# A change to a kernel

A Trainium2 kernel in raw Bass. Each change is traced through the code before it is run; then its result is given, and at the end why.

## The inputs

From the reference program:

~~~python
D_MODEL = 1024
BATCH = 1
SEQ = 256
DEPTH = 2
GRID_W = 64
CTX_LEN = 256
D_INNER = 2 * D_MODEL
SSD_WIDTH = D_INNER // 2
SSD_HEAD_DIM = 64
SSD_HEADS = SSD_WIDTH // SSD_HEAD_DIM
SSD_GROUPS = 2
SSD_STATE = 128
SSD_TAPS = 5
SSD_CHUNK = 128
CONF_WIDTH = D_INNER // 4
CONF_TAPS = 31
SC_WIDTH = D_INNER // 4
SC_TAPS = 3
D_FF = 2816
N_MOD = 9
MACARON_WEIGHT = 0.5
EPS = 1e-6
GN = SSD_GROUPS * SSD_STATE
XBC_WIDTH = SSD_WIDTH + 2 * GN
SSD_IN = XBC_WIDTH + 2 * SSD_HEADS
IN_WIDTH = SSD_IN + SSD_WIDTH + 2 * CONF_WIDTH + 3 * SC_WIDTH
kernel_name = "hybrid_ssd_conformer_shortconv_dit_block"
_drawn_inputs = setup_inputs
def setup_inputs(seed: int = 0) -> dict:
    key = jax.random.key(seed)
    ks = iter(jax.random.split(key, 32))
    nrm = lambda shape, s: jax.random.normal(next(ks), shape, jnp.float32) * s
    L = DEPTH
    dt0 = jnp.exp(jax.random.uniform(next(ks), (L, 2, SSD_HEADS), jnp.float32, np.log(1e-3), np.log(1e-1)))
    return {
        'x': nrm((BATCH, SEQ, D_MODEL), 1.0),
        'c': nrm((BATCH, D_MODEL), 1.0),
        'ctx': nrm((BATCH, CTX_LEN, D_MODEL), 1.0),
        'c_ctx': nrm((D_MODEL,), 1.0),
        'w_mod': nrm((L, D_MODEL, N_MOD * D_MODEL), D_MODEL ** -0.5),
        'b_mod': nrm((L, N_MOD * D_MODEL), 0.02),
        'norm_pre': 1.0 + nrm((L, 3, D_MODEL), 0.05),
        'norm_post': 1.0 + nrm((L, 3, D_MODEL), 0.05),
        'ffn_w_gate': nrm((L, 2, D_MODEL, D_FF), D_MODEL ** -0.5),
        'ffn_w_up': nrm((L, 2, D_MODEL, D_FF), D_MODEL ** -0.5),
        'ffn_w_down': nrm((L, 2, D_FF, D_MODEL), D_FF ** -0.5),
        'w_in': nrm((L, D_MODEL, IN_WIDTH), D_MODEL ** -0.5),
        'ssd_conv_w': nrm((L, SSD_TAPS, XBC_WIDTH), SSD_TAPS ** -0.5),
        'ssd_conv_b': nrm((L, XBC_WIDTH), 0.02),
        'ssd_dt_bias': dt0 + jnp.log(-jnp.expm1(-dt0)),
        'ssd_a_log': jnp.log(jax.random.uniform(next(ks), (L, 2, SSD_HEADS), jnp.float32, 1.0, 16.0)),
        'ssd_d': 1.0 + nrm((L, SSD_HEADS), 0.1),
        'ssd_norm': 1.0 + nrm((L, SSD_WIDTH), 0.05),
        'conf_conv_w': nrm((L, CONF_TAPS, CONF_WIDTH), CONF_TAPS ** -0.5),
        'conf_conv_b': nrm((L, CONF_WIDTH), 0.02),
        'conf_ln_g': 1.0 + nrm((L, CONF_WIDTH), 0.05),
        'conf_ln_b': nrm((L, CONF_WIDTH), 0.02),
        'sc_conv_w': nrm((L, SC_TAPS, SC_WIDTH), SC_TAPS ** -0.5),
        'sc_conv_b': nrm((L, SC_WIDTH), 0.02),
        'w_out': nrm((L, D_INNER, D_MODEL), D_INNER ** -0.5),
    }
def setup_inputs(seed=0):
    import zlib
    import numpy as np
    out = dict(_drawn_inputs(seed))
    spreads = {}
    factors = {'ssd_conv_b': 7.398,
     'ssd_d': 6.263,
     'ssd_norm': 3.129,
     'conf_conv_b': 8.0,
     'conf_ln_g': 5.852,
     'conf_ln_b': 35.163,
     'sc_conv_b': 7.854,
     'ctx': 4.19}
    for name, (base, spread) in spreads.items():
        noise = np.random.default_rng([zlib.crc32(name.encode()), seed]).standard_normal(out[name].shape)
        drawn = base * np.exp(spread * noise) if base else spread * noise
        out[name] = jnp.asarray(drawn.astype(out[name].dtype))
    for name, factor in factors.items():
        out[name] = (out[name] * factor).astype(out[name].dtype)
    return out
~~~

## The kernel

This version passes the check below. Parts that the changes do not touch are left out, as marked.

~~~python
from contextlib import ExitStack
import concourse.bass as bass
from concourse import mybir
F32 = mybir.dt.float32
F32R = mybir.dt.float32r
ALU = mybir.AluOpType
ACT = mybir.ActivationFunctionType
P = 128
CTX = 256
TOK = 512
TT = TOK // P
GRID = 64
EPS = 1e-6
FULL = (0, TOK)
LATENT = (CTX, TOK - CTX)
class Signal:
    def __init__(self, sem):
        self.sem, self.base, self.count = sem, 0, 0
    def inc(self, n=1):
        self.count += n
        return self.sem
    def at(self, k):
        return k + self.base if not isinstance(k, int) or k > 0 else self.base
    def landed(self, k):
        return 16 * k + self.base
    def own(self, but=0):
        return self.count - but
# ... lines 28 to 36 left out
def panel_src(w, k0, kn, c0):
    return w[k0 * P:(k0 + kn) * P, bass.ds(c0, 2 * P)].rearrange("(k p) n -> p k n", p=P)
def load_panel(K, sp, slot, src, kn):
    sp.dma_start(K.raw[:, slot, 0:kn, :], src).then_inc(K.raw_full[slot].inc(16), 16)
def weight_hi(K, act, panel_k, slot, half, kn, nth):
    act.wait_ge(K.raw_full[slot].sem, K.raw_full[slot].landed(panel_k))
    act.wait_ge(K.half_done.sem, K.half_done.at(nth - 1))
    ins = K.nc.scalar.activation(K.wh[:, half, 0:kn, :], K.raw[:, slot, 0:kn, half * P:half * P + P],
                                 ACT.Copy)
# ... lines 46 to 48 left out
    ins = K.nc.vector.tensor_tensor(K.wl[:, half, 0:kn, :], K.raw[:, slot, 0:kn, half * P:half * P + P],
                                    r32(K.wh[:, half, 0:kn, :]), ALU.subtract)
    ins.then_inc(K.lo_done.inc(), 1)
def weight_hi_parts(K, act, panel_k, slot, half, nth):
    act.wait_ge(K.raw_full[slot].sem, K.raw_full[slot].landed(panel_k))
    act.wait_ge(K.half_done.sem, K.half_done.at(nth - 1))
    for done, k in ((K.hi_first, slice(0, 4)), (K.hi_done, slice(4, 8))):
        ins = K.nc.scalar.activation(K.wh[:, half, k, :], K.raw[:, slot, k, half * P:half * P + P], ACT.Copy)
        ins.then_inc(done.inc(), 1)
def weight_lo_pool(K, pool, slot, half, kn, nth):
    for high, count, done, k in ((K.hi_first, nth - 1, K.lo_first, slice(0, 4)), (K.hi_done, nth + 1, K.lo_pool, slice(4, 8))):
        pool.wait_ge(high.sem, high.at(count))
        ins = K.nc.gpsimd.tensor_tensor(K.wl[:, half, k, :], K.raw[:, slot, k, half * P:half * P + P],
                                        r32(K.wh[:, half, k, :]), ALU.subtract)
        ins.then_inc(done.inc(), 1)
def split_ahead_act(K, act, halves=(0, 1)):
    act.wait_ge(K.raw_full[0].sem, K.raw_full[0].own())
    act.wait_ge(K.half_done.sem, K.half_done.own())
    for half in halves:
        ins = K.nc.scalar.activation(K.wh[:, half, :, :], K.raw[:, 0, :, half * P:half * P + P], ACT.Copy)
        ins.then_inc(K.hi_done.inc(), 1)
def split_ahead_dve(K, dve, halves=(0, 1)):
    for half in halves:
        dve.wait_ge(K.hi_done.sem, K.hi_done.own(1 - half))
        ins = K.nc.vector.tensor_tensor(K.wl[:, half, :, :], K.raw[:, 0, :, half * P:half * P + P],
                                        r32(K.wh[:, half, :, :]), ALU.subtract)
        ins.then_inc(K.lo_done.inc(), 1)
def product_half(K, pe, bank, half, kn, xh, xl, tok, first, last, nth, ready=None, after_k=None, low=None,
                 done="half"):
# ... lines 78 to 87 left out
        ins = K.nc.tensor.matmul(bank[:, 0:tn], K.wl[:, half, k, :], h, start=False, stop=last and k == kn - 1)
# ... lines 89 to 92 left out
def product_first_pair(K, pe, banks, uh, ul, tok):
# ... lines 94 to 97 left out
    for step in range(8 + behind):
        for half, k in ((0, step), (1, step - behind)):
# ... lines 100 to 103 left out
            K.nc.tensor.matmul(bank[:, 0:tn], K.wh[:, half, k, :], h, start=k == 0, stop=False)
            K.nc.tensor.matmul(bank[:, 0:tn], K.wh[:, half, k, :], l, start=False, stop=False)
# ... lines 106 to 114 stand in the diff
    if panel == first and group:
        pe.wait_ge(K.mod_row.sem, K.mod_row.at(group))
    n = panel - first
    row, region = 2 * (n % GROUP_ROWS), n // GROUP_ROWS
    for k in range(8):
        tile = COL * (k % 4)
        cond = K.cond[:, COL - 2 + COL * k - row:2 * COL - 2 + COL * k - row]
        out = K.bank[4][tile:tile + COL, region * 2 * P:(region + 1) * 2 * P]
        ins = K.nc.tensor.matmul(out, cond, raw[:, k, :], start=n == 0 and k < 4, stop=True, skip_group_check=True)
    ins.then_inc(K.mod_mm.inc(), 1)
def mod_rows_dve(K, dve, panel, panels, group):
    dve.wait_ge(K.mod_mm.sem, K.mod_mm.at(panel + 1))
# ... lines 127 to 139 stand in the diff
        turned = K.bank[bank][:, region * 2 * COL:(region + 1) * 2 * COL].rearrange("p (t j s) -> p t j s", t=2, s=2)[:, :, 0:n, :]
        f = q + 2 * region * GROUP_ROWS
        out = K.mod[:, layer, f:f + 2 * n, :].rearrange("p (j t) s -> p t j s", t=2)
        bias = K.par[:, layer, 0, f:f + 2 * n].rearrange("p (j t) -> p t j", t=2)
        for t in range(2):
            ins = K.nc.vector.tensor_tensor(out[:, t], turned[:, t], bias[:, t].unsqueeze(2).to_broadcast([P, n, 2]), ALU.add)
    ins.then_inc(K.mod_evac.inc(), 1)
# ... lines 147 to 149 left out
        ins = K.nc.tensor.matmul(K.bank[5 - s][:, t:t + 1], src[:, a + t * P:a + t * P + P], K.ones[:, 0:1],
                                 start=first and t == 0, stop=last, skip_group_check=True)
    ins.then_inc(K.stat_done[s].inc(), 1)
def pair_sums_dve(K, dve, squares, tok, i, nth):
    a, b = squares[:, 2 * i, 0:tok[1]], squares[:, 2 * i + 1, 0:tok[1]]
    dve.wait_ge(K.square_ready[0].sem, K.square_ready[0].at(8 * nth + 2 * i + 2))
    K.nc.vector.tensor_tensor(a, a, b, ALU.add).then_inc(K.pair_ready[0].inc(), 1)
# ... lines 157 to 163 left out
    ins = K.nc.scalar.activation(K.ms[:, 2 * s:2 * s + n], K.bank[5 - s][:, 0:n], ACT.Sqrt, scale=1.0 / width, bias=K.eps[:, 0:1])
# ... lines 165 to 171 left out
def rstd_pe(K, pe, tn, nth, s, bank_tokens=TOK):
    pe.wait_ge(K.rstd_ready[s].sem, K.rstd_ready[s].at(nth))
    for t in range(tn // P):
        bank, at = K.bank[6 + s + t * P // bank_tokens], t * P % bank_tokens
        ins = K.nc.tensor.matmul(bank[:, at:at + P], K.rstd[:, 2 * s + t:2 * s + t + 1].to_broadcast([P, P]), K.ident[:, :],
                                 start=True, stop=True)
# ... lines 178 to 180 left out
def prenorm_act(K, act, layer, which, tok, un_buf, uh):
    t0 = tok[0]
    for j in range(8):
        un = un_buf[:, j % 2, :]
        act.wait_ge(K.un_ready.sem, K.un_ready.at(j + 1))
        for s, a in streams(tok):
            ins = K.nc.scalar.activation(uh[:, j, t0 + a:t0 + a + CTX], un[:, a:a + CTX], ACT.Identity,
                                         bias=K.mod[:, layer, 24 * which + j, s:s + 1])
        ins.then_inc(K.uh_ready.inc(), 1)
def pre_gain_dve(K, dve, layer, which):
    nc = K.nc
    scale = K.mod[:, layer, 8 * (3 * which + 1):8 * (3 * which + 2), :]
    dve.wait_ge(K.mod_evac.sem, K.mod_evac.own())
    nc.vector.tensor_scalar(K.gain[:, :, :], scale, 1.0, None, ALU.add).then_inc(K.dve_step.inc(), 1)
    dve.wait_ge(K.dve_step.sem, K.dve_step.own())
    g = K.par[:, layer, 0, 72 + 8 * which:80 + 8 * which].unsqueeze(2).to_broadcast([P, 8, 2])
    nc.vector.tensor_tensor(K.gain[:, :, :], K.gain[:, :, :], g, ALU.mult).then_inc(K.dve_step.inc(), 1)
def prenorm_dve(K, dve, layer, which, tok, un_buf, uh, ul):
    t0 = tok[0]
    nc = K.nc
    def normed(j):
        dve.wait_ge(K.ul_ready.sem, K.ul_ready.own())
# ... lines 203 to 216 left out
def post_gain_dve(K, dve, layer, which, weight):
    nc = K.nc
    gate = K.mod[:, layer, 8 * (3 * which + 2):8 * (3 * which + 3), :]
    dve.wait_ge(K.mod_evac.sem, K.mod_evac.own())
    nc.vector.tensor_scalar(K.pgain[:, :, :], gate, weight, None, ALU.mult).then_inc(K.dve_step.inc(), 1)
    dve.wait_ge(K.dve_step.sem, K.dve_step.own())
    g = K.par[:, layer, 0, 96 + 8 * which:104 + 8 * which].unsqueeze(2).to_broadcast([P, 8, 2])
    nc.vector.tensor_tensor(K.pgain[:, :, :], K.pgain[:, :, :], g, ALU.mult).then_inc(K.pgain_ready.inc(), 1)
def post_tile_act(K, act, bank, j, tok, y, part=None, added=0):
# ... lines 226 to 232 left out
        ins = K.nc.scalar.activation(y[:, j, a:a + CTX], bank[:, a - a0:a - a0 + CTX], ACT.Copy, scale=K.pgain[:, j, s:s + 1])
    ins.then_inc(K.y_ready.inc(), 1)
def post_tile_dve(K, dve, at, ready, added):
# ... lines 236 to 239 left out
    total, more = K.sq[:, 0, a:a + n], K.sq[:, 1, a:a + n]
    K.nc.vector.tensor_tensor(total, total, more, ALU.add).then_inc(K.sq_added.inc(), 1)
POOL_TILES = (0, 1, 3, 4, 6)
OWN_TILES = (2, 5, 7)
SQUARE_ORDER = (0, 2, 1, 3, 5, 4, 6, 7)
def residual_tile_dve(K, dve, i, s, a, j, tok, y):
    t0 = tok[0] + a
    own = y[:, j, a:a + CTX]
    if j in POOL_TILES:
        K.nc.vector.tensor_tensor(own, own, K.bank[6 + s][:, 0:CTX], ALU.mult).then_inc(K.yr_ready.inc(), 1)
        return
    n = OWN_TILES.index(j)
    part = K.bank[2 - 2 * i + n // 2][:, n % 2 * CTX:n % 2 * CTX + CTX]
    K.nc.vector.tensor_tensor(part, own, K.bank[6 + s][:, 0:CTX], ALU.mult).then_inc(K.yb_ready.inc(), 1)
    dve.wait_ge(K.yb_ready.sem, K.yb_ready.at(3 * i + n + 1))
    ins = K.nc.vector.tensor_tensor(K.res[:, j, t0:t0 + CTX], K.res[:, j, t0:t0 + CTX], part, ALU.add)
# ... lines 256 to 269 left out
    ins = K.nc.scalar.activation(y[:, j, a:a + CTX], K.res[:, j, t0:t0 + CTX], ACT.Square)
    ins.then_inc(K.square_ready[s].inc(), 1)
def warm_pe(K, n, bank=4):
    for _ in range(n):
        K.nc.tensor.matmul(K.bank[bank][:, 0:2 * P], K.ident[:, :], K.tri[:, :, :].rearrange("p d n -> p (d n)"), start=True, stop=True)
class OutProduct:
    def __init__(self, K, w, parts, order, xh, xl, tok, xtok, y, halves, panels, before, next_norm, gain, mods=0,
                 mod_h=0, mod_layer=0, mod_q=0):
        self.K, self.w, self.parts, self.xh, self.xl, self.tok, self.xtok, self.y = K, w, parts, xh, xl, tok, xtok, y
        self.order = order
        self.halves, self.panels = halves, panels
        self.streams = streams(tok)
        self.sums = [before.get(s, (0, 0, 0))[0] for s in range(2)]
        self.norms = [before.get(s, (0, 0, 0))[1] for s in range(2)]
        self.squares = [before.get(s, (0, 0, 0))[2] for s in range(2)]
# ... lines 285 to 290 stand in the diff
        self.last = [p == max(q for q in range(len(order)) if order[q][0] == order[p][0]) for p in range(len(order))]
    def src(self, p):
        pair, part = self.order[p]
        return panel_src(self.w, self.kstart[part], self.parts[part], 2 * P * pair), self.parts[part]
# ... lines 295 to 302 stand in the diff
                src, kn = following[p + 2 - self.n_panels]
# ... lines 304 to 306 left out
            load_panel(K, sp, p % 2, src, kn)
    def pe(self, pe, bank_free, before, ready):
        K, n = self.K, 0
        ends = self.streams[-1]
        def part(half, i, nth, first, last, after_k=None):
# ... lines 312 to 314 left out
            k0, kn = self.kstart[part_no], self.parts[part_no]
# ... lines 316 to 318 left out
        for p, (pair, part_no) in enumerate(self.order):
            k0 = self.kstart[part_no]
            for half in range(2):
                j = 2 * pair + half
                if pair < 3:
# ... lines 324 to 328 left out
                    product_half(K, pe, K.bank[2 * (pair % 2) + half], half, self.parts[part_no], lambda k: self.xh(k0 + k),
                                 lambda k: self.xl(k0 + k), self.xtok, self.first[p], self.last[p], self.halves + n,
                                 ready.get(n))
# ... lines 332 to 346 stand in the diff
            part(half, 0, nth + half, False, True)
        if len(self.streams) == 2:
            def sums_after(k):
                if k == 4:
                    self.sums_pe(pe, 0)
# ... lines 352 to 356 left out
            if self.mods:
                pe.wait_ge(K.mod_evac.sem, K.mod_evac.own())
# ... lines 359 to 375 left out
        K, (s, a) = self.K, self.streams[i]
# ... lines 377 to 382 left out
        K, (s, a) = self.K, self.streams[i]
# ... lines 384 to 386 left out
    def act(self, act, skip=0):
        K = self.K
        for n in range(2 * self.n_panels + 2):
# ... lines 390 to 396 stand in the diff
                act.wait_ge(K.half_done.sem, K.half_done.at(self.halves + n - 1))
                post_tile_act(K, act, K.bank[2 * (j // 2 % 2) + j % 2], j, self.tok, self.y, None, j - 1 if j >= 2 else 0)
        def tile(i, half):
            last_stream = i == len(self.streams) - 1
            done, count = (K.half_done, self.halves + 2 * self.n_panels - 1 + half) if last_stream else (K.part_done, 1 + half)
            act.wait_ge(done.sem, done.at(count))
# ... lines 403 to 432 left out
    def dve(self, dve, skip=0):
        K = self.K
        for n in range(2 * self.n_panels + 2):
            p, half = n // 2, n % 2
            if skip <= n < 2 * self.n_panels:
                weight_lo(K, dve, p % 2, half, self.parts[self.order[p][1]], self.halves + n)
# ... lines 439 to 456 stand in the diff
            s = self.streams[i][0]
            rstd_dve(K, dve, CTX, self.norms[s] + norm, s)
        def residual(i, begin, end):
            s, a = self.streams[i]
            if begin == 0:
# ... lines 462 to 465 left out
        def pair(i, n):
            s, a = self.streams[i]
            dve.wait_ge(K.square_ready[s].sem, K.square_ready[s].at(self.squares[s] + 2 * n + 2))
            total, more = (self.y[:, j, a:a + CTX] for j in SQUARE_ORDER[2 * n:2 * n + 2])
            K.nc.vector.tensor_tensor(total, total, more, ALU.add).then_inc(K.pair_ready[s].inc(), 1)
# ... lines 471 to 502 left out
def feed_forward(K, layer, which, tok, mod_layer, mod_q, mods_loop, mods_down, following, next_norm):
# ... lines 504 to 506 left out
    w_mod = K.w_mod[mod_layer] if mod_layer is not None else None
    t0, tn = tok
    FT = K.d_ff // P
    pairs = FT // 2
# ... lines 511 to 517 stand in the diff
            hf = under.enter_context(nc.sbuf_tensor("hf" + tag, [P, FT, tn], F32))
        hl = mem.enter_context(nc.sbuf_tensor("hl" + tag, [P, FT, tn], F32R))
        with ExitStack() as up_mem:
# ... lines 521 to 527 stand in the diff
                         lambda dve: post_gain_dve(K, dve, layer, which, 0.5), mods_down, 4 * pairs if mods_loop else 0, mod_layer,
                         mod_q + (4 * pairs if mods_loop else 0))
        store = None if next_norm else Store(K, mem)
        block = mem.enter_context(nc.Block(no_gpsimd_drain=True))
        @block.sync
        def _(sp):
# ... lines 534 to 549 stand in the diff
            out.sp(sp, following)
            if store:
                store.sp(sp)
        @block.tensor
        def _(pe):
            def trip(i, first):
                for half in range(4):
                    if half % 2 == 0:
                        pe.wait_ge((K.silu_done, K.prod_done)[half // 2].sem, (K.silu_done, K.prod_done)[half // 2].at(2 * i))
# ... lines 559 to 570 stand in the diff
                if late and i == 4:
                    late.pe(pe)
# ... lines 573 to 621 left out
        def _(dve):
            prenorm_dve(K, dve, layer, which, tok, sil, uh, ul)
            def product(i, j):
                dve.wait_ge(K.silu_done.sem, K.silu_done.at(2 * i + j + 1))
                dve.wait_ge(K.half_done.sem, K.half_done.at(4 * i + 2 + j + 1))
                ins = nc.vector.tensor_tensor(hf[:, 2 * i + j, :], sil[:, j, 0:tn], K.bank[2 + j][:, 0:tn], ALU.mult)
                ins.then_inc(K.prod_done.inc(), 1)
            def hidden_lo(f):
                dve.wait_ge(K.hh_done.sem, K.hh_done.at(f + 1))
# ... lines 631 to 647 stand in the diff
            for i in range(1, pairs - 1):
                trip(i, False, False)
                if late and i == 5:
                    late.dve(dve)
            trip(pairs - 1, False, True)
# ... lines 653 to 657 left out
class ScanPlan:
    def __init__(self, last):
        self.seqs = (0, 1)
        self.with_y = {0: not last, 1: True}
        self.states = {0: [(0, 0), (1, 0), (1, 1), (0, 1)], 1: [(0, 0), (1, 1)]}
        self.lo_on_dve = tuple(range(SCAN_AT + 1, SCAN_AT + 9))
# ... lines 664 to 668 left out
    def low_parts(self, K, n):
        if n < 2 or n in self.lo_on_dve:
            return self.low_there(K, n), None
        count = n + 1 - len([i for i in range(n + 1) if i < 2 or i in self.lo_on_dve])
        return (K.lo_first.sem, K.lo_first.at(count)), (K.lo_pool.sem, K.lo_pool.at(count))
    def unit(self, n):
# ... lines 675 to 678 left out
        steps, at = [], 0
# ... lines 680 to 686 left out
    def prev(seq, c, d):
        first = c == 0 if d == 0 else c == 1
# ... lines 689 to 705 left out
NH = len(HALVES)
# ... lines 707 to 726 left out
def mix_in(K, M, layer, last, following):
    nc = K.nc
    plan = ScanPlan(last)
    part = LATENT if last else FULL
    p0, pn = part
    steps_per_half = 2 if last else 4
    with ExitStack() as mem:
        def sb(name, shape, dt=F32):
            return mem.enter_context(nc.sbuf_tensor(f"{name}_{layer}", shape, dt))
# ... lines 736 to 741 left out
        with ExitStack() as early:
            def sb_early(name, shape, dt=F32):
                return early.enter_context(nc.sbuf_tensor(f"{name}_{layer}", shape, dt))
# ... lines 745 to 767 left out
        cum_rows = nc.dram_tensor(f"cum_rows_{layer}", [P, P], F32).ap()
# ... lines 769 to 771 left out
        par = K.par[:, layer]
# ... lines 773 to 776 left out
        def _(sp):
            src = K.w_in[layer][:, DT0:DT0 + 32].rearrange("(k p) n -> p k n", p=P)
# ... lines 779 to 781 left out
            for p in range(NH // 2):
                panel = w_in_panel(K, layer, p + 2) if p + 2 < NH // 2 else following[p + 2 - NH // 2]
# ... lines 784 to 1069 left out
        def _(dve):
# ... lines 1071 to 1172 left out
            for n in range(NH + 2):
# ... lines 1174 to 1296 left out
                if n >= 2 and HALVES[n - 2][0] == "xbc":
# ... lines 1298 to 1301 left out
                    for k in (0, 1, 3, 4):
                        if k:
                            ins.then_inc(K.dve_step.inc(), 1)
                            dve.wait_ge(K.dve_step.sem, K.dve_step.own())
# ... lines 1306 to 1310 left out
HEADS, HD, GH = 16, 64, 8
MIX_ORDER = [(0, 1), (1, 1), (0, 0), (1, 0), (2, 0), (2, 1), (3, 0), (3, 1)]
def mix_out(K, M, layer, last, following):
# ... lines 1314 to 1316 left out
    with ExitStack() as mem:
        def sb(name, shape, dt=F32):
            return mem.enter_context(nc.sbuf_tensor(f"{name}_{layer}", shape, dt))
# ... lines 1320 to 1324 left out
        block = mem.enter_context(nc.Block(no_gpsimd_drain=True))
# ... lines 1326 to 1359 left out
        def _(dve):
            def normed(j):
                z = M.xbc[:, j, t0:t0 + tn]
                nc.vector.tensor_tensor(z, z, K.bank[6][:, 0:tn], ALU.mult).then_inc(K.yn_ready.inc(), 1)
# ... lines 1364 to 1386 left out
def mixer(K, layer, last, following):
    nc = K.nc
    M = Kern()
    with ExitStack() as mem:
        def sb(name, shape, dt=F32):
            return mem.enter_context(nc.sbuf_tensor(f"{name}_{layer}", shape, dt))
# ... lines 1393 to 1398 left out
PACKS = 3
def param_rows(K, layer):
    I = K.inputs
    rows = lambda ap: ap.rearrange("(a p) -> a p", p=P)
    return [
# ... lines 1404 to 1410 left out
        (2, 76, rows(I["conf_ln_g"][layer])),
        (2, 80, rows(I["conf_ln_b"][layer])),
        (2, 84, I["sc_conv_w"][layer].rearrange("k (a p) -> (k a) p", p=P)),
        (2, 96, rows(I["sc_conv_b"][layer])),
        (2, 100, rows(I["ssd_norm"][layer])),
# ... lines 1416 to 1424 stand in the diff
        for pack, row, src in param_rows(K, 1):
            sp.dma_start(self.pr[row:row + src.shape[0], pack, :], src).then_inc(K.params_late.inc(16), 16)
        for layer in range(K.layers):
            row = I["ssd_d"][layer].rearrange("(o h) -> o h", o=1).to_broadcast([P, 16])
            sp.dma_start(K.dload[:, layer, :], row).then_inc(K.small_in.inc(16), 16)
            for src, dst in ((I["ssd_dt_bias"], K.dtb), (I["ssd_a_log"], K.alog)):
                row = src[layer].rearrange("(o d) h -> o (d h)", o=1).to_broadcast([P, 32])
                sp.dma_start(dst[:, layer, :], row).then_inc(K.small_in.inc(16), 16)
    def pe(self, pe):
        K = self.K
        pe.wait_ge(K.params_late.sem, K.params_late.at(16 * len(param_rows(K, 1))))
        for n, rows in enumerate(PACK_ROWS):
            ins = K.nc.tensor.transpose(K.bank[5 + n][:, 0:rows], self.pr[0:rows, n, :], K.ident[0:rows, 0:rows])
        ins.then_inc(K.turn.inc(), 1)
    def act(self, act):
        K = self.K
        act.wait_ge(K.turn.sem, K.turn.at(1))
        for n, rows in enumerate(PACK_ROWS):
            ins = K.nc.scalar.activation(K.par[:, 1, n, 0:rows], K.bank[5 + n][:, 0:rows], ACT.Copy)
        ins.then_inc(K.turned.inc(), 1)
    def dve(self, dve):
        K = self.K
        dve.wait_ge(K.small_in.sem, K.small_in.at(16 * 3 * K.layers))
        for half in range(2):
            h = slice(64 * half, 64 * half + 64)
            d = K.dload[h, :, :].rearrange("p l (j two) -> p l two j", two=2)[:, :, half, :]
            K.nc.vector.tensor_copy(K.dskip[h, :, :], d).then_inc(K.small_seen.inc(), 1)
def opening(K, following):
    nc, I = K.nc, K.inputs
    L = K.layers
    with ExitStack() as mem:
        xt = mem.enter_context(nc.sbuf_tensor("xt", [P, TT, 8 * P], F32))
        pr = mem.enter_context(nc.sbuf_tensor("pr", [P, PACKS, P], F32))
        cr = mem.enter_context(nc.sbuf_tensor("cr", [16, P], F32))
        stage = mem.enter_context(nc.sbuf_tensor("stage", [P, 8, 8, 2 * P], F32))
        K.rows = mem.enter_context(nc.sbuf_tensor("mod_rows", [P, 4 * P], F32))
        block = mem.enter_context(nc.Block(no_gpsimd_drain=True))
# ... lines 1462 to 1464 left out
        def _(sp):
            sp.dma_start(cr[0:8, :], I["c_ctx"].rearrange("(a p) -> a p", p=P)).then_inc(K.cond_in.inc(16), 16)
            sp.dma_start(cr[8:16, :], I["c"][0].rearrange("(a p) -> a p", p=P)).then_inc(K.cond_in.inc(16), 16)
            for n in range(8):
                if n == 6:
                    load_panel(K, sp, 0, *following[0])
                src = panel_src(K.w_mod[0], 0, 8, 2 * P * n)
                sp.dma_start(stage[:, n, :, :], src).then_inc(K.stage_full[n].inc(16), 16)
            load_panel(K, sp, 1, *following[1])
        @block.gpsimd
        def _(pool):
            def select(out, pattern, base, mult, op, fill, after):
                pool.wait_ge(K.const_step.sem, after)
                return nc.gpsimd.affine_select(out=out, in_=out, compare_op=op, fill=fill, base=base,
                                               pattern=pattern, channel_multiplier=mult)
            nc.gpsimd.memset(K.ones[:, :], 1.0).then_inc(K.const_step.inc(), 1)
            nc.gpsimd.memset(K.ident[:, :], 0.0).then_inc(K.const_step.inc(), 1)
            nc.gpsimd.memset(K.tri[:, 0, :], 1.0).then_inc(K.const_step.inc(), 1)
            nc.gpsimd.memset(K.tri[:, 1, :], 1.0).then_inc(K.const_step.inc(), 1)
# ... lines 1484 to 1489 stand in the diff
            select(K.fold[:, :], [[-1, COL]], 0, 1, ALU.not_equal, 1.0, n).then_inc(K.fold_step.inc(), 1)
            for tile in range(1, 4):
                pool.wait_ge(K.fold_step.sem, K.fold_step.at(tile))
                nc.gpsimd.affine_select(out=K.fold[:, :], in_=K.fold[:, :], compare_op=ALU.not_equal, fill=1.0, base=-COL * tile,
                                        pattern=[[-1, COL]], channel_multiplier=1).then_inc(K.fold_step.inc(), 1)
            for d, (step, mult) in enumerate((([[1, P]], -1), (line, 1))):
                select(K.tri[:, d, :], step, 0, mult, ALU.is_ge, 0.0, n).then_inc(K.const_step.inc(), 1)
        @block.tensor
        def _(pe):
            def params():
# ... lines 1500 to 1502 left out
                for n in range(PACKS):
                    rows = PACK_ROWS[n]
                    ins = nc.tensor.transpose(K.bank[n][:, 0:rows], pr[0:rows, n, :], K.ident[0:rows, 0:rows])
                    ins.then_inc(K.turn.inc(), 1)
            def mods(first, end):
# ... lines 1508 to 1514 stand in the diff
            mods(0, 2)
# ... lines 1516 to 1537 left out
        def _(act):
            def params():
                for n in range(PACKS):
                    rows = PACK_ROWS[n]
                    act.wait_ge(K.turn.sem, K.turn.at(10 + n))
                    ins = nc.scalar.activation(K.par[:, 0, n, 0:rows], K.bank[n][:, 0:rows], ACT.Copy)
                    ins.then_inc(K.turned.inc(), 1)
            for t in range(TT):
                act.dma_start(xt[:, t, :], x_tiles[t]).then_inc(K.x_in.inc(16), 16)
# ... lines 1547 to 1553 stand in the diff
                act.wait_ge(K.turn.sem, K.turn.at(2 + j))
                nc.scalar.activation(K.res[:, j, :], K.bank[j % 4][:, :], ACT.Copy).then_inc(K.res_tail.inc(), 1)
# ... lines 1556 to 1565 left out
        def _(dve):
# ... lines 1567 to 1578 left out
            dve.wait_ge(K.turned.sem, K.turned.at(PACKS))
# ... lines 1580 to 1582 left out
class Store:
    BANKS = (0, 1, 5, 6)
    def __init__(self, K, mem):
        self.K = K
        self.ot = mem.enter_context(K.nc.sbuf_tensor("ot", [P, 2, 8 * P], F32))
    def pe(self, pe):
        K = self.K
# ... lines 1590 to 1596 left out
    def act(self, act):
        K = self.K
        for n in range(4):
# ... lines 1600 to 1602 left out
            ins.then_inc(K.turned.inc(), 1)
    def sp(self, sp):
        K = self.K
        for n in range(4):
            half = slice(n // 2 * 4 * P, (n // 2 + 1) * 4 * P)
# ... lines 1608 to 1614 stand in the diff
    K.layers = inputs["w_mod"].shape[0]
    K.d_ff = inputs["ffn_w_gate"].shape[3]
    K.w_mod, K.w_gate, K.w_up, K.w_down = (inputs[n] for n in ("w_mod", "ffn_w_gate", "ffn_w_up", "ffn_w_down"))
    K.w_in, K.w_out = inputs["w_in"], inputs["w_out"]
    assert inputs["w_mod"].shape[1] == 8 * P and K.d_ff % (2 * P) == 0 and 16 * P < K.d_ff <= 24 * P
    L = K.layers
    with ExitStack() as ctx:
        def sb(name, shape, dt=F32):
            return ctx.enter_context(nc.sbuf_tensor(name, shape, dt))
        K.signals = []
        def signal(name):
            K.signals.append(Signal(ctx.enter_context(nc.semaphore(name))))
            return K.signals[-1]
        K.a_exp = signal("a_exp")
        K.act_read = signal("act_read")
        K.act_step = signal("act_step")
        K.b_ready = signal("b_ready")
        K.b_turned = signal("b_turned")
        K.cb_mm = signal("cb_mm")
        K.cb_ready = signal("cb_ready")
        K.cent_ready = signal("cent_ready")
        K.cond_in = signal("cond_in")
        K.cond_ready = signal("cond_ready")
        K.const_step = signal("const_step")
        K.conv_done = signal("conv_done")
        K.cum_read = signal("cum_read")
        K.cum_ready = signal("cum_ready")
        K.decay_ready = signal("decay_ready")
        K.cumt_mm = signal("cumt_mm")
        K.cumt_out = signal("cumt_out")
        K.cumt_saved = signal("cumt_saved")
        K.decay_in = [signal(f"decay_in{n}") for n in range(DECAYS)]
        K.dt_abs = signal("dt_abs")
        K.dt_exp = signal("dt_exp")
        K.dt_ln = signal("dt_ln")
        K.dt_out = signal("dt_out")
        K.dt_mm = signal("dt_mm")
        K.dt_rows = signal("dt_rows")
        K.dt_raw = signal("dt_raw")
        K.dt_ready = signal("dt_ready")
        K.dt_u = signal("dt_u")
        K.dtw_hi = signal("dtw_hi")
        K.dtw_in = signal("dtw_in")
        K.dtw_ready = signal("dtw_ready")
        K.dve_read = signal("dve_read")
        K.dve_step = signal("dve_step")
        K.e_ready = signal("e_ready")
        K.g_ready = signal("g_ready")
        K.half_done = signal("half_done")
        K.hh_done = signal("hh_done")
        K.hi_done = signal("hi_done")
        K.hi_first = signal("hi_first")
        K.lo_first = signal("lo_first")
        K.hl_done = signal("hl_done")
        K.ln_ready = signal("ln_ready")
        K.lo_pool = signal("lo_pool")
        K.lo_done = signal("lo_done")
        K.m_ready = signal("m_ready")
        K.mean_ready = signal("mean_ready")
        K.mod_evac = signal("mod_evac")
        K.fold_step = signal("fold_step")
# ... lines 1676 to 1681 stand in the diff
        K.pads_zero = signal("pads_zero")
        K.part_done = signal("part_done")
        K.params_in = signal("params_in")
        K.params_late = signal("params_late")
        K.pgain_ready = signal("pgain_ready")
        K.prod_done = signal("prod_done")
        K.rb_ready = [signal(f"rb_ready{s}") for s in range(2)]
        K.res_ready = signal("res_ready")
        K.res_tail = signal("res_tail")
        K.yr_ready = signal("yr_ready")
        K.yb_ready = signal("yb_ready")
        K.square_ready = [signal(f"square_ready{s}") for s in range(2)]
        K.pair_ready = [signal(f"pair_ready{s}") for s in range(2)]
# ... lines 1695 to 1718 left out
        K.z_used = signal("z_used")
        K.xh_ready = signal("xh_ready")
# ... lines 1721 to 1733 stand in the diff
        K.tri = sb("tri", [P, 2, P])
        K.dskip = sb("dskip", [P, L, 8])
# ... lines 1736 to 1770 left out
~~~

## The check

Each version is built for the chip and then run in the instruction-level simulator with its race detector on. The run must end, and the outputs must be finite and agree with the reference within bounds. A version can fail by a data race, a semaphore race, a deadlock, NaN or inf, wrong values, a read of memory that it has not written, or a refusal by the build. The simulator fills memory that was never written with NaN and refuses most reads of bytes that still belong to an earlier tile.

## Change 1, to the kernel above

~~~diff
--- before.py
+++ after.py
@@ -106,9 +106,62 @@
             ins = K.nc.tensor.matmul(bank[:, 0:tn], K.wl[:, half, k, :], h, start=False, stop=k == 7)
             if k == 7:
                 ins.then_inc(K.half_done.inc(), 1)
-def load_mod(K, sp, w_mod, q, panel):
-    sp.wait_ge(K.mod_mm.sem, K.mod_mm.at(panel - 1))
-    sp.dma_start(K.raw_mod[:, panel % 2], panel_src(w_mod, 0, 8, P * q)).then_inc(K.mod_full[panel % 2].inc(16), 16)
+MOD_TILES = 4
+CHUNK_K = 2
+CHUNKS_PER_SET = 8 // CHUNK_K
+CHUNK_STEPS = 2 * CHUNK_K
+MOD_SLOTS = 3
+def load_mod(K, sp, w_mod, q, chunk):
+    k0, c0 = chunk % CHUNKS_PER_SET * CHUNK_K, P * (q + chunk // CHUNKS_PER_SET * MOD_TILES)
+    src = w_mod[k0 * P:(k0 + CHUNK_K) * P, bass.ds(c0, MOD_TILES * P)].rearrange("(k p) n -> p k n", p=P)
+    sp.wait_ge(K.mod_step.sem, K.mod_step.at(CHUNK_STEPS * (chunk - MOD_SLOTS + 1)))
+    sp.dma_start(K.raw_mod[:, chunk % MOD_SLOTS], src).then_inc(K.mod_full[chunk % MOD_SLOTS].inc(16), 16)
+def mod_weigh_dve(K, dve, chunk, first, sums):
+    n, part = (chunk - first) // CHUNKS_PER_SET, chunk % CHUNKS_PER_SET
+    full = K.mod_full[chunk % MOD_SLOTS]
+    dve.wait_ge(full.sem, full.landed(chunk // MOD_SLOTS + 1))
+    if part == 0:
+        dve.wait_ge(K.mod_mm.sem, K.mod_mm.at(sums + n // 2))
+    for kk in range(CHUNK_K):
+        k = part * CHUNK_K + kk
+        for s in range(2):
+            total, w = K.mod_acc[:, n % 2, s, :], K.raw_mod[:, chunk % MOD_SLOTS, kk, :]
+            c = K.cond[:, COL - 2 + COL * k + s:COL - 1 + COL * k + s]
+            if k == 0:
+                ins = K.nc.vector.tensor_scalar(total, w, c, None, ALU.mult)
+            else:
+                dve.wait_ge(K.mod_step.sem, K.mod_step.own(1))
+                ins = K.nc.vector.scalar_tensor_tensor(total, w, c, total, ALU.mult, ALU.add)
+            ins.then_inc(K.mod_step.inc(), 1)
+def mod_sum_pe(K, pe, n, count, first, group):
+    if group and n == 0:
+        pe.wait_ge(K.mod_row.sem, K.mod_row.at(group))
+    sets = min(2, count - n)
+    pe.wait_ge(K.mod_step.sem, K.mod_step.at(CHUNK_STEPS * (first + CHUNKS_PER_SET * (n + sets))))
+    for i in range(sets):
+        for s in range(2):
+            tile, row = COL * (2 * i + s), 2 * (n + i) + s
+            ins = K.nc.tensor.matmul(K.bank[4][tile:tile + COL, :], K.unit[:, COL - 1 - row:2 * COL - 1 - row], K.mod_acc[:, i, s, :],
+                                     start=n == 0, stop=True, skip_group_check=True)
+    ins.then_inc(K.mod_mm.inc(), 1)
+def mod_set_rows_dve(K, dve, sums, group):
+    dve.wait_ge(K.mod_mm.sem, K.mod_mm.at(sums))
+    dve.wait_ge(K.mod_fold.sem, K.mod_fold.at(group))
+    K.nc.vector.tensor_copy(K.rows[:, :], K.bank[4][:, :]).then_inc(K.mod_row.inc(), 1)
+def mod_set_turn_pe(K, pe, group):
+    pe.wait_ge(K.mod_row.sem, K.mod_row.at(group + 1))
+    pe.wait_ge(K.mod_evac.sem, K.mod_evac.at(group))
+    for t in range(MOD_TILES):
+        ins = K.nc.tensor.matmul(K.bank[7][:, t * COL:t * COL + COL], K.rows[:, t * P:t * P + P], K.fold[:, :], start=True, stop=True)
+    ins.then_inc(K.mod_fold.inc(), 1)
+def mod_set_out_dve(K, dve, layer, q, sets, group):
+    dve.wait_ge(K.mod_fold.sem, K.mod_fold.at(group + 1))
+    turned = K.bank[7][:, 0:MOD_TILES * COL].rearrange("p (t j s) -> p t j s", t=MOD_TILES, s=2)[:, :, 0:sets, :]
+    out = K.mod[:, layer, q:q + MOD_TILES * sets, :].rearrange("p (j t) s -> p t j s", t=MOD_TILES)
+    bias = K.par[:, layer, 0, q:q + MOD_TILES * sets].rearrange("p (j t) -> p t j", t=MOD_TILES)
+    for t in range(MOD_TILES):
+        ins = K.nc.vector.tensor_tensor(out[:, t], turned[:, t], bias[:, t].unsqueeze(2).to_broadcast([P, sets, 2]), ALU.add)
+    ins.then_inc(K.mod_evac.inc(), 1)
 COL = 32
 GROUP_ROWS = COL // 2
 def mod_mm(K, pe, raw, panel, group, first):
@@ -127,13 +180,13 @@
     dve.wait_ge(K.mod_fold.sem, K.mod_fold.at(group))
     cols = 2 * P * -(-panels // GROUP_ROWS)
     K.nc.vector.tensor_copy(K.rows[:, 0:cols], K.bank[4][:, 0:cols]).then_inc(K.mod_row.inc(), 1)
-def mod_turn_pe(K, pe, panels, group, bank=7):
+def mod_turn_pe(K, pe, panels, group, bank):
     pe.wait_ge(K.mod_row.sem, K.mod_row.at(group + 1))
     pe.wait_ge(K.mod_evac.sem, K.mod_evac.at(group))
     for t in range(2 * -(-panels // GROUP_ROWS)):
         ins = K.nc.tensor.matmul(K.bank[bank][:, t * COL:t * COL + COL], K.rows[:, t * P:t * P + P], K.fold[:, :], start=True, stop=True)
     ins.then_inc(K.mod_fold.inc(), 1)
-def mod_out_dve(K, dve, layer, q, panels, group, bank=7):
+def mod_out_dve(K, dve, layer, q, panels, group, bank):
     dve.wait_ge(K.mod_fold.sem, K.mod_fold.at(group + 1))
     for region in range(-(-panels // GROUP_ROWS)):
         n = min(panels - region * GROUP_ROWS, GROUP_ROWS)
@@ -285,6 +338,8 @@
         self.mods, self.mod_h, self.mod_layer, self.mod_q = mods, mod_h, mod_layer, mod_q
         self.next_norm, self.norm_follows, self.gain = next_norm, bool(next_norm), gain
         self.mod_group = 1 if mod_h else 0
+        self.mod_sets, self.loop_sets = mods // MOD_TILES, mod_h // MOD_TILES
+        self.loop_sums = (self.loop_sets + 1) // 2
         self.kstart = [sum(parts[:n]) for n in range(len(parts))]
         self.n_panels = len(order)
         self.first = [p == min(q for q in range(len(order)) if order[q][0] == order[p][0]) for p in range(len(order))]
@@ -295,8 +350,9 @@
     def sp(self, sp, following):
         K = self.K
         for p in range(self.n_panels):
-            if p < self.mods // 2:
-                load_mod(K, sp, K.w_mod[self.mod_layer], self.mod_q + 2 * p, self.mod_h // 2 + p)
+            for c in (2 * p + 1, 2 * p + 2):
+                if MOD_SLOTS - 1 - self.mod_h < c < self.mods:
+                    load_mod(K, sp, K.w_mod[self.mod_layer], self.mod_q - self.mod_h, self.mod_h + c)
             if p + 2 < self.n_panels:
                 src, kn = self.src(p + 2)
             elif p + 2 - self.n_panels < len(following):
@@ -332,15 +388,14 @@
                 elif not self.last[p]:
                     for i in range(len(self.streams)):
                         part(half, i, self.halves + n, self.first[p], False)
-                h = self.mod_h + n
-                if half and n < self.mods:
-                    full = K.mod_full[h // 2 % 2]
-                    pe.wait_ge(full.sem, full.landed(h // 4 + 1))
-                    mod_mm(K, pe, K.raw_mod[:, h // 2 % 2], h // 2, self.mod_group, self.mod_h // 2)
-                if n == 0 and self.mod_group:
-                    mod_turn_pe(K, pe, self.mod_h // 2, 0)
+                if n == 0 and self.loop_sets % 2:
+                    mod_sum_pe(K, pe, self.loop_sets - 1, self.loop_sets, 0, 0)
+                if n == 1 and self.mod_group:
+                    mod_set_turn_pe(K, pe, 0)
+                if n < self.mods and (n % 8 == 7 or n == self.mods - 1):
+                    mod_sum_pe(K, pe, n // 8 * 2, self.mod_sets, self.mod_h, self.mod_group)
                 if self.mods and n == self.mods + 1:
-                    mod_turn_pe(K, pe, self.mods // 2, self.mod_group)
+                    mod_set_turn_pe(K, pe, self.mod_group)
                 n += 1
         nth = self.halves + n - 2
         for half in range(2):
@@ -390,7 +445,7 @@
             p, half = n // 2, n % 2
             if skip <= n < 2 * self.n_panels:
                 weight_hi(K, act, self.panels + p // 2, p % 2, half, self.parts[self.order[p][1]], self.halves + n)
-            if n == 2:
+            if n == 6:
                 act.wait_ge(K.pgain_ready.sem, K.pgain_ready.at(1))
             if n >= 2 and self.last[p - 1] and self.order[p - 1][0] < 3:
                 j = 2 * self.order[p - 1][0] + half
@@ -439,18 +494,20 @@
             if n >= 2 and self.last[p - 1] and 0 < self.order[p - 1][0] * 2 + half < 6:
                 j = 2 * self.order[p - 1][0] + half
                 post_tile_dve(K, dve, (0, self.tok[1]), j + 1, j - 1)
-            if n == 0 and self.mod_group:
-                mod_rows_dve(K, dve, self.mod_h // 2 - 1, self.mod_h // 2, 0)
-            if n == 1:
+            if n == 1 and self.mod_group:
+                mod_set_rows_dve(K, dve, self.loop_sums, 0)
+            if n < self.mods:
+                mod_weigh_dve(K, dve, self.mod_h + n, self.mod_h, self.loop_sums)
+            if n == 2:
                 if self.mod_group:
-                    mod_out_dve(K, dve, self.mod_layer, self.mod_q - self.mod_h, self.mod_h // 2, 0)
+                    mod_set_out_dve(K, dve, self.mod_layer, self.mod_q - self.mod_h, self.loop_sets, 0)
                 self.gain(dve)
-            if n == 2 and self.next_norm:
+            if n == 3 and self.next_norm:
                 pre_gain_dve(K, dve, *self.next_norm)
             if self.mods and n == self.mods + 1:
-                mod_rows_dve(K, dve, (self.mod_h + self.mods) // 2 - 1, self.mods // 2, self.mod_group)
+                mod_set_rows_dve(K, dve, self.loop_sums + (self.mod_sets + 1) // 2, self.mod_group)
         if self.mods:
-            mod_out_dve(K, dve, self.mod_layer, self.mod_q, self.mods // 2, self.mod_group)
+            mod_set_out_dve(K, dve, self.mod_layer, self.mod_q, self.mod_sets, self.mod_group)
         def tile_squares(i, half):
             post_tile_dve(K, dve, (self.streams[i][1], CTX), 7 + 2 * i + half, 5 + (half and 1 + 2 * i))
         def factors(i, norm):
@@ -511,7 +568,8 @@
     with ExitStack() as mem:
         tag = f"{layer}{which}"
         if mods_loop or mods_down:
-            K.raw_mod = mem.enter_context(nc.sbuf_tensor("raw_mod" + tag, [P, 2, 8, 2 * P], F32))
+            K.raw_mod = mem.enter_context(nc.sbuf_tensor("raw_mod" + tag, [P, MOD_SLOTS, CHUNK_K, MOD_TILES * P], F32))
+            K.mod_acc = mem.enter_context(nc.sbuf_tensor("mod_acc" + tag, [P, 2, 2, MOD_TILES * P], F32))
             K.rows = mem.enter_context(nc.sbuf_tensor("mod_rows" + tag, [P, 4 * P], F32))
         hh = mem.enter_context(nc.sbuf_tensor("hh" + tag, [P, FT, tn], F32R))
         with ExitStack() as under:
@@ -521,7 +579,7 @@
             uh = up_mem.enter_context(nc.sbuf_tensor("uh" + tag, [P, 8, TOK], F32R))
             ul = up_mem.enter_context(nc.sbuf_tensor("ul" + tag, [P, 8, TOK], F32R))
             sil = up_mem.enter_context(nc.sbuf_tensor("sil" + tag, [P, 2, TOK], F32))
-            late = LateParams(K, up_mem) if (layer, which) == (0, 0) else None
+            late = LateParams(K) if (layer, which) == (0, 0) else None
         y = mem.enter_context(nc.sbuf_tensor("y" + tag, [P, 8, TOK], F32))
         out = OutProduct(K, w_down, (8, 8, FT - 16), [(pair, part) for pair in range(4) for part in ((0, 1, 2) if pair < 3 else (2, 0, 1))], lambda k: hh[:, k, :], lambda k: hl[:, k, :], tok, (0, tn), y,
                          4 * pairs, pairs, {}, next_norm,
@@ -534,16 +592,18 @@
             def next_panels(i, gate, up):
                 sp.wait_ge(K.lo_done.sem, K.lo_done.at(4 * i + 2))
                 load_panel(K, sp, 0, *gate)
-                if mods_loop:
-                    load_mod(K, sp, w_mod, mod_q + 4 * i + 2, 2 * i + 1)
+                mod_chunks(4 * i + 3, 4 * i + 4)
                 sp.wait_ge(K.lo_done.sem, K.lo_done.at(4 * i + 4))
                 load_panel(K, sp, 1, *up)
-            if mods_loop:
-                load_mod(K, sp, w_mod, mod_q, 0)
+                mod_chunks(4 * i + 4, 4 * i + 6)
+            def mod_chunks(begin, end):
+                for c in range(begin, min(end, CHUNKS_PER_SET * pairs + mods_down)):
+                    if mods_loop:
+                        load_mod(K, sp, w_mod, mod_q, c)
+            for c in range(MOD_SLOTS if mods_loop or mods_down else 0):
+                load_mod(K, sp, w_mod, mod_q, c)
             for i in range(pairs - 1):
                 next_panels(i, (panel_src(w_gate, 0, 8, 2 * P * i + 2 * P), 8), (panel_src(w_up, 0, 8, 2 * P * i + 2 * P), 8))
-                if mods_loop:
-                    load_mod(K, sp, w_mod, mod_q + 4 * i + 4, 2 * i + 2)
                 if late and i == 1:
                     late.sp(sp)
             next_panels(pairs - 1, out.src(0), out.src(1))
@@ -559,12 +619,12 @@
                     if first and half == 0:
                         product_first_pair(K, pe, K.bank, uh, ul, tok)
                     elif not (first and half == 1):
+                        def sums_after(k):
+                            if k == 1:
+                                mod_sum_pe(K, pe, i - 2, pairs, 0, 0)
                         product_half(K, pe, K.bank[half], half % 2, 8, lambda k: uh[:, k, :], lambda k: ul[:, k, :], tok,
-                                     True, True, 4 * i + half)
-                    if mods_loop and half % 2:
-                        panel = 2 * i + half // 2
-                        pe.wait_ge(K.mod_full[panel % 2].sem, K.mod_full[panel % 2].landed(panel // 2 + 1))
-                        mod_mm(K, pe, K.raw_mod[:, panel % 2], panel, 0, 0)
+                                     True, True, 4 * i + half, None,
+                                     sums_after if mods_loop and half == 0 and i >= 2 and i % 2 == 0 else None)
             trip(0, True)
             for i in range(1, pairs):
                 trip(i, False)
@@ -631,17 +691,24 @@
                 ins = nc.vector.tensor_tensor(hl[:, f, :], hf[:, f, :], r32(hh[:, f, :]), ALU.subtract)
                 ins.then_inc(K.hl_done.inc(), 1)
             def trip(i, first, last):
+                def weigh(part):
+                    if mods_loop:
+                        mod_weigh_dve(K, dve, CHUNKS_PER_SET * i + part, 0, 0)
                 if not first:
                     weight_lo(K, dve, 0, 1, 8, 4 * i + 1)
                 if not first:
                     hidden_lo(2 * i - 1)
+                weigh(0)
                 weight_lo(K, dve, 1, 0, 8, 4 * i + 2)
+                weigh(1)
                 weight_lo(K, dve, 1, 1, 8, 4 * i + 3)
+                weigh(2)
                 if not last:
                     weight_lo(K, dve, 0, 0, 8, 4 * i + 4)
                 else:
                     weight_lo(K, dve, 0, 0, out.parts[0], 4 * pairs)
                 product(i, 0)
+                weigh(3)
                 hidden_lo(2 * i)
                 product(i, 1)
             trip(0, True, False)
@@ -1416,9 +1483,9 @@
     ]
 PACK_ROWS = (120, 124, 108)
 class LateParams:
-    def __init__(self, K, mem):
+    def __init__(self, K):
         self.K = K
-        self.pr = mem.enter_context(K.nc.sbuf_tensor("pr_late", [P, PACKS, P], F32))
+        self.pr = K.rows[:, 0:PACKS * P].rearrange("p (n r) -> p n r", n=PACKS)
     def sp(self, sp):
         K, I = self.K, self.K.inputs
         assert K.layers == 2
@@ -1484,6 +1551,9 @@
             nc.gpsimd.memset(K.cond[:, :], 0.0).then_inc(K.const_step.inc(), 1)
             nc.gpsimd.memset(K.fold[:, :], 0.0).then_inc(K.const_step.inc(), 1)
             nc.gpsimd.memset(K.eps[:, :], EPS).then_inc(K.const_step.inc(), 1)
+            nc.gpsimd.memset(K.unit[:, 0:COL - 1], 0.0).then_inc(K.const_step.inc(), 1)
+            nc.gpsimd.memset(K.unit[:, COL - 1:COL], 1.0).then_inc(K.const_step.inc(), 1)
+            nc.gpsimd.memset(K.unit[:, COL:], 0.0).then_inc(K.const_step.inc(), 1)
             n = K.const_step.count
             line = [[-1, P]]
             select(K.ident[:, :], line, 0, 1, ALU.not_equal, 1.0, n).then_inc(K.const_step.inc(), 1)
@@ -1508,7 +1578,7 @@
                 for panel in range(first, end):
                     pe.wait_ge(K.stage_full[panel].sem, K.stage_full[panel].landed(1))
                     mod_mm(K, pe, stage[:, panel], panel, 0, 0)
-            pe.wait_ge(K.const_step.sem, K.const_step.at(10))
+            pe.wait_ge(K.const_step.sem, K.const_step.at(13))
             pe.wait_ge(K.cond_in.sem, K.cond_in.at(32))
             nc.tensor.transpose(K.bank[0][:, 0:16], cr[:, :], K.ident[0:16, 0:16]).then_inc(K.turn.inc(), 1)
             pe.wait_ge(K.cond_ready.sem, K.cond_ready.at(1))
@@ -1547,7 +1617,7 @@
             for pack, row, src in param_rows(K, 0):
                 act.dma_start(pr[row:row + src.shape[0], pack, :], src).then_inc(K.params_in.inc(16), 16)
             act.wait_ge(K.turn.sem, K.turn.at(1))
-            act.wait_ge(K.const_step.sem, K.const_step.at(10))
+            act.wait_ge(K.const_step.sem, K.const_step.at(13))
             cond = K.cond[:, COL - 2:COL - 2 + 8 * COL].rearrange("p (k c) -> p k c", c=COL)[:, :, 0:2]
             nc.scalar.activation(cond, K.bank[0][:, 0:16].rearrange("p (s k) -> p k s", k=8), ACT.Silu).then_inc(K.cond_ready.inc(), 1)
             for j in range(1, 8, 2):
@@ -1608,7 +1678,7 @@
             sp.wait_ge(K.turned.sem, K.turned.at(n + 1))
             sp.dma_start(K.out[0, n % 2 * P:(n % 2 + 1) * P, half], self.ot[:, n % 2, half]).then_inc(K.stored.inc(16), 16)
         sp.wait_ge(K.stored.sem, K.stored.at(64))
-FILLER = 142
+FILLER = 142 - 64
 def hybrid_block(nc, inputs, out):
     K = Kern()
     K.nc, K.inputs, K.out = nc, inputs, out
@@ -1676,6 +1746,7 @@
         K.mod_fold = signal("mod_fold")
         K.mod_mm = signal("mod_mm")
         K.mod_row = signal("mod_row")
+        K.mod_step = signal("mod_step")
         K.ms_ready = [signal(f"ms_ready{s}") for s in range(2)]
         K.off_mm = signal("off_mm")
         K.off_used = signal("off_used")
@@ -1721,13 +1792,14 @@
         K.xl_ready = signal("xl_ready")
         K.yn_ready = signal("yn_ready")
         K.raw_full = [signal(f"raw_full{n}") for n in range(2)]
-        K.mod_full = [signal(f"mod_full{n}") for n in range(2)]
+        K.mod_full = [signal(f"mod_full{n}") for n in range(MOD_SLOTS)]
         K.stage_full = [signal(f"stage_full{n}") for n in range(8)]
         K.bank = [ctx.enter_context(nc.psum_tensor(f"bank{n}", [P, 512], F32)) for n in range(8)]
         K.par = sb("par", [P, L, PACKS, P])
         K.mod = sb("mod", [P, L, 72, 2])
         K.cond = sb("cond", [P, COL - 2 + 8 * COL])
         K.fold = sb("fold", [P, COL])
+        K.unit = sb("unit", [P, 2 * COL])
         K.gain, K.pgain = sb("gain", [P, 8, 2]), sb("pgain", [P, 8, 2])
         K.ms, K.rstd, K.eps = sb("ms", [P, TT]), sb("rstd", [P, TT]), sb("eps", [P, 16])
         K.ident, K.ones = sb("ident", [P, P]), sb("ones", [P, P])
~~~

### Trace

1. Hunks in order.
- Hunk 1 replaces `load_mod` by chunk loads (2 k-tiles x 512 columns, 3 slots). It adds `mod_weigh_dve`, `mod_sum_pe`, `mod_set_rows_dve`, `mod_set_turn_pe` and `mod_set_out_dve`, touching `raw_mod`, `mod_acc`, `unit`, banks 4 and 7, `mod_step`, `mod_mm`, `mod_row`, `mod_fold` and `mod_evac`.
- Hunk 2 drops the default of `bank` in the panel versions.
- The `OutProduct` hunks add set counts, load chunks `2p+1, 2p+2`, place the sum and turn calls, move the `pgain_ready` wait to n == 6, and reorder the DVE gains.
- The `feed_forward` hunks change `raw_mod` and add `mod_acc`. `LateParams` loses its own memory. The SP loop now uses `mod_chunks`, PE sums run in even trips, and DVE calls `weigh(0..3)`.
- `LateParams` views `K.rows`.
- The opening adds three memsets of `unit` and moves the waits from 10 to 13.
- `FILLER` becomes 78. The last hunks add `mod_step` and `unit`, and make the `mod_full` signals three.

2. `const_step`. Memsets: ones, ident, two tri, cond, fold, eps make 7, plus three for `unit`, 10. Selects with this signal: ident and two tri, 3. The total is 13, which the two changed waits ask for. The slices 0:31, 31:32 and 32:64 cover `unit` completely, so its first PE read sees written bytes.

3. Operands of the weighing.
`scalar_tensor_tensor(total, w, c, total, ALU.mult, ALU.add)` has two SBUF tensor inputs and a `[P, 1]` pointer scalar, all starting at partition 0, so the different-quadrant case of the Trainium skill's "VectorE: DVE Perf Modes" does not arise. The column `COL - 2 + COL*k + s` is where the opening's `cond` view puts k, s. The k = 0 step writes `mod_acc` before anything reads it.

4. Is the read-after-write on `total` ordered? Each step increments `mod_step`, and a step with k > 0 waits `own(1)`, all earlier steps but the newest. Steps alternate s = 0, 1, so the step that wrote the same total is the second newest and is covered. The skill asks for such a wait on one engine, and it is there.

5. Slot reuse. Chunk c overwrites chunk c-3's slot and waits for `CHUNK_STEPS * (chunk - MOD_SLOTS + 1)` = 4(c-2) steps. That is exactly the end of chunk c-3. For c = 3 it is 4, and for c = 9 it is 28. When each chunk is loaded once, no load can overtake a reader.

6. Which chunks does SP load in the gate/up loop, when `mods_loop` is set? The prologue is `for c in range(MOD_SLOTS if ...)`: 0, 1, 2. Then `next_panels(i)` calls `mod_chunks(4 * i + 3, 4 * i + 4)` and `mod_chunks(4 * i + 4, 4 * i + 6)`, with an exclusive end.
- i = 0: 3, then 4, 5.
- i = 1: 7, then 8, 9.
- i = 2: 11, then 12, 13.
- i = 5: 23, then 24, 25.
- i = 10 (last, pairs = 2816/256 = 11): 43, then 44, 45 if `mods_down` allows.
That is three chunks per trip. Chunks 6, 10, 14 and so on are in no range. The removed loads in `for i in range(pairs - 1)` have no replacement after `next_panels`, and the hunk shows the loop whole.

7. Which chunks does DVE consume? `trip(i)` calls `weigh(0)` to `weigh(3)`, chunk `CHUNKS_PER_SET * i + part`: 0..3, 4..7, 8..11. All four of each trip are consumed, 6 included, as trip 1's `weigh(2)`.

8. Following chunk 6 by semaphore. Slot 6 % 3 = 0. DVE waits `full.landed(6 // 3 + 1)` = 48 above the base. Slot 0 has received chunk 0 (16) and chunk 3 (32). The next slot 0 load in SP order is chunk 9.
- Before it, chunk 7 waits for 20 steps (chunks 0..4) and chunk 8 for 24 steps (chunks 0..5). Both can be met.
- Chunk 9 waits for `mod_step` at 4 * 7 = 28, which needs chunk 6's four steps.
- Chunk 6's steps stand behind the DVE wait for 48.
So DVE waits on chunk 9's increment and SP waits on DVE. No other printed line increments `mod_full[0]` in this block, and SP, stopped there, never reaches `OutProduct.sp`. The cycle closes on every schedule.

9. Could SP stop earlier for another cause? `next_panels(1)` waits for `lo_done` 6 and 8. In trip 1 DVE issues `weight_lo(...4i+2)` and `4i+3` before `weigh(2)`, so 7 low parts from this block are done; the wait for 4i+4 = 8 needs `weight_lo(K, dve, 0, 0, 8, 4 * i + 4)`, which stands after `weigh(2)`. The count is checked with trip 0: its `weight_lo(1,0)`, `weight_lo(1,1)` and `weight_lo(0,0)` plus the two `split_ahead` parts give 5, so trip 1 before `weigh(2)` adds 3, giving 8, if both split-ahead halves are done here (those call lines are left out). With 8, SP reaches chunks 8 and 9 and stops as in step 8. With fewer, SP stops at the wait for 8, still blocked by DVE at chunk 6. Either way the same DVE wait is never met.

10. Does a `mods_loop` call exist? The opening makes 8 panels, 16 of the 72 tiles of layer 0. The remaining 56 exceed the at most 24 tiles that the down product's loop could carry in one call. The calls themselves are left out, but the `mods_loop` branches and the two-group protocol are used by the passing kernel. A first layer with 44 tiles in the loop and 12 in the down product fits 72.

11. Remaining places, briefly. `OutProduct.sp` at p = 0 with `mod_h` = 44 loads c = 1 as chunk 45, which `next_panels(10)` also loads. That duplicate is a second disagreement, reached only after the first.
`K.rows` as `pr`: late DMAs start after `next_panels(1)`, and `mod_set_rows_dve` waits for sums that PE issues after `late.pe`, so the alias is ordered.
The `pgain_ready` wait at n == 6 precedes the first post tile, since the last part of pair 0 is p = 2 and the tile follows at n = 6.
`mod_sum_pe` at n = 0 with two sets starts all four quadrants of bank 4. Later sums accumulate in bank 4, where the zero columns of `unit` add only zero to the other rows.

12. SBUF: `raw_mod` goes from 16384 to 12288 bytes per partition, `mod_acc` adds 8192, and `pr_late` gives back 1536 while the up part lives. `unit` adds 256. Growth is a few KiB against a total that cannot be formed here, so a refusal is possible but unsupported.

13. Weighing. The certain fault is the missing chunk 4i+6 in `mod_chunks`: DVE waits for a third landing in slot 0 while SP waits for DVE's 28 steps. It is met in trip 1 of the first feed-forward with `mods_loop`, before the duplicated chunk 45 or any output. No race was found on the way there. The forecast is a deadlock.

Verdict before the run: it deadlocks (chance of passing: 3 in 100).

### Result

The version deadlocked.

~~~text
DeadlockException: Deadlock detected!
simulate(): machine quiescent with 51 timeline(s) still parked — deadlock:
  core 0 I-2495: parked on SemWait { wait: SyncWait { sync_type: semaphore, id: 169, ant_name: Some("yr_ready"), wait_mode: sem_ge_imm, wait_value: Some(1), wait_reg: None }, receive_overhead_ns: 35 }
  core 0 I-2578: parked on SemWait { wait: SyncWait { sync_type: semaphore, id: 164, ant_name: Some("prod_done"), wait_mode: sem_ge_imm, wait_value: Some(3), wait_reg: None }, receive_overhead_ns: 8 }
  core 0 I-3068: parked on SemWait { wait: SyncWait { sync_type: semaphore, id: 207, ant_name: Some("mod_full0"), wait_mode: sem_ge_imm, wait_value: Some(48), wait_reg: None }, receive_overhead_ns: 11 }
[cut]
~~~

## Trying a fix

Steps 6 to 8 found this: I-3068, `mod_full0` at 48, is the wait for chunk 6. `prod_done` 3 and `yr_ready` 1 are DVE products behind it; the list is cut. Supplying 4i+6 also makes step 11's duplicate cover chunks 45 and 46, so `OutProduct.sp` must start later.

~~~diff
--- before.py
+++ after.py
@@ -352,5 +352,5 @@
         for p in range(self.n_panels):
             for c in (2 * p + 1, 2 * p + 2):
-                if MOD_SLOTS - 1 - self.mod_h < c < self.mods:
+                if MOD_SLOTS - 1 < c < self.mods:
                     load_mod(K, sp, K.w_mod[self.mod_layer], self.mod_q - self.mod_h, self.mod_h + c)
             if p + 2 < self.n_panels:
@@ -596,5 +596,5 @@
                 sp.wait_ge(K.lo_done.sem, K.lo_done.at(4 * i + 4))
                 load_panel(K, sp, 1, *up)
-                mod_chunks(4 * i + 4, 4 * i + 6)
+                mod_chunks(4 * i + 4, 4 * i + 7)
             def mod_chunks(begin, end):
                 for c in range(begin, min(end, CHUNKS_PER_SET * pairs + mods_down)):
~~~

Trip i now loads 4i+3 to 4i+6. Chunk 4i+6 waits for `weigh(3)`, which needs only panels already loaded. The last trip loads 44, 45 and 46, and the down product continues at 47, each chunk once; without loop chunks its prologue still supplies 0 to 2. The remaining risk is a hidden fault in the sums, gains or row alias, or a call with other counts, none of which the first run reached. Chance of passing: 86 in 100.

The patched version passed the check.

The run confirms that the two edits together pass; the patched version was not run on a chip. The patch cures the fault and gives up nothing of the change; the printed lines show no other place to mend. The edit in `mod_chunks` was not tested alone, so the harm of a duplicate load is not proven. "Needs only panels already loaded" leaves something out: `weigh(3)` also needs chunk 4i+3 and stands behind `product(i, 0)`, which waits for `silu_done` and `half_done`. SP issues chunk 4i+3, and the panels behind those two waits, before chunk 4i+6, so the conclusion holds.

## Why change 1 failed

The rule that decides the case is in the code: DVE takes every chunk once and in order and counts the landings in each slot. SP must therefore issue every chunk once, in order within its slot, and before any load whose wait on `mod_step` needs that chunk weighed. This holds across the prologue, the trips and the handover to `OutProduct.sp`. The semaphore values show that a chip would hang too. The loads that the change removed, `load_mod(..., 2 * i + 2)` among them, gave the passing kernel one load per panel.

The trace in hindsight. Steps 6 to 8 decided it, and the run confirms them. Step 9 is false in "7 low parts from this block are done" and in "the wait for 4i+4 = 8 needs `weight_lo(K, dve, 0, 0, 8, 4 * i + 4)`": the count before `weigh(2)` is 2 + 3 + 3 = 8, which the step itself reaches afterwards, given both split-ahead halves.

That premise, and step 10's split of 44 and 12 tiles, rested on left-out calls. The message settles that chunks are weighed in the loop, not the split. The try's numbers 45 to 47 at the handover rest on the same left-out calls.

Step 11's second fault, chunk 45 loaded twice when `mod_h` is 44, is real in the printed bounds. The patched version lacks it, since `OutProduct.sp` now starts at c = 3.

To carry over. When a change regroups loads into chunks with their own slots, list the chunk numbers the loader issues over the prologue, two trips and the handover to the next phase, and compare them with the numbers the consumer takes.
